# A change to a kernel

A Trainium2 kernel in raw Bass. Each change is traced through the code before it is run; then its result is given, and at the end why.

## The inputs

From the reference program:

~~~python
D_MODEL = 2048
BATCH = 1
SEQ = 512
DEPTH = 1
CTX_LEN = 256
GRID_W = 64
EPS = 1e-6
MIX_W = D_MODEL
HY_W = D_MODEL // 4
MLA_HEADS = 8
MLA_DN = 128
MLA_DR = 64
MLA_DV = 128
MLA_W = MLA_HEADS * MLA_DV
Q_RANK = D_MODEL // 4
KV_RANK = D_MODEL // 8
POOL_W = D_MODEL // 4
POOL_WINDOWS = (2, 4, 8, 16)
N_POOL_GROUPS = len(POOL_WINDOWS)
POOL_GROUP = POOL_W // N_POOL_GROUPS
SHORT_CONV = 3
FILTER_EMB = 33
FILTER_BANDS = (FILTER_EMB - 1) // 2
FILTER_HIDDEN = 64
DECAY_TARGET = 1e-2
FAST_DECAY = 0.3
SLOW_DECAY = 1.5
ROPE_BASE = 10000.0
Q_BLOCK = 128
ATTN_SCALE = (MLA_DN + MLA_DR) ** -0.5
OFF_HY = 0
OFF_HY_G = OFF_HY + 3 * HY_W
OFF_Q = OFF_HY_G + HY_W
OFF_KV = OFF_Q + Q_RANK
OFF_KR = OFF_KV + KV_RANK
OFF_MLA_G = OFF_KR + MLA_DR
OFF_POOL = OFF_MLA_G + MLA_W
OFF_POOL_G = OFF_POOL + POOL_W
N_IN = OFF_POOL_G + POOL_W
kernel_name = "hybrid_hyena_mla_pool_prefix_dit"
~~~

The reference program's inputs, by name, type and shape:

~~~text
x: float32 [1, 512, 2048]
c: float32 [1, 2048]
ctx: float32 [1, 256, 2048]
c_ctx: float32 [2048]
norm_g: float32 [1, 2048]
w_ada: float32 [1, 2048, 6144]
b_ada: float32 [1, 6144]
w_in: float32 [1, 2048, 4928]
hy_conv_w: float32 [1, 3, 1536]
hy_conv_b: float32 [1, 1536]
hf_w1: float32 [1, 33, 64]
hf_b1: float32 [1, 64]
hf_freq: float32 [1, 64]
hf_w2: float32 [1, 64, 64]
hf_b2: float32 [1, 64]
hf_w3: float32 [1, 64, 2048]
hy_bias: float32 [1, 2, 512]
q_norm_g: float32 [1, 512]
w_uq: float32 [1, 512, 1536]
kv_norm_g: float32 [1, 256]
w_ukv: float32 [1, 256, 2048]
w_pool: float32 [1, 4, 128, 128]
pool_scale: float32 [1, 512]
w_out: float32 [1, 2048, 2048]
final_norm_g: float32 [2048]
~~~

## The kernel

This version passes the check below. Parts that the changes do not touch are left out, as marked.

~~~python
import math
from contextlib import ExitStack
import numpy as np
import concourse.bass as bass
from concourse import mybir
F32 = mybir.dt.float32
F32R = mybir.dt.float32r
ALU = mybir.AluOpType
ACT = mybir.ActivationFunctionType
AX = mybir.AxisListType
P = 128
D = 2048
KT = D // P
L = 512
LC = 256
LK = L + LC
EPS = 1e-6
HEADS, DN, DR, DV = 8, 128, 64, 128
SCALE = (DN + DR) ** -0.5
HF = L // 2
P_BSH, P_BSC, P_NG = 0, 16, 32
P_CW, P_CB, P_HB, P_QG, P_KG, P_PS = 48, 84, 96, 104, 108, 110
# ... lines 23 to 25 left out
U_COLS = U_KV + 3 * LK
A_TILES = 5
B_GROUPS = 17
# ... lines 29 to 43 stand in the diff
SIDES = (1, 7, 6, 4, 2, 5, 3)
# ... lines 45 to 57 left out
def backbone(nc, mem, t, out):
    U, UG, at = mem["U"], mem["UG"], mem["at"]
    ident, ones, eps = mem["ident"], mem["ones"], mem["eps"]
    with ExitStack() as ctx:
# ... lines 62 to 68 left out
        mod, scale_bias = alloc("mod", 4 * KT), alloc("scale_bias", KT)
        nrm, small, shift_cols = alloc("nrm", 8), alloc("hy_small", 8), alloc("shift_cols", 8)
        psum = ctx.enter_context(nc.psum_tensor("pp", [P, 8, 512], F32))
        ps = [psum[:, i, :] for i in range(8)]
        AW = A_TILES * P
        FREE = 43.75
        h_hi, h_lo = at("h_hi", FREE, KT * L, F32R), at("h_lo", FREE + 16, KT * L, F32R)
        wb_hi = at("w_hi", FREE + 32, 2 * 1024, F32R)
        wb_raw, wb_lo = at("w_raw", FREE + 36, KW * 1024), at("w_lo", FREE + 36, KW * 1024, F32R)
        TAB, TMP = FREE + 42, FREE + 54
        c_in_place, tmp, rstd, rstd_c = at("c_raw", TAB, KT * LC), at("h_tmp", TAB + 8, 2 * LK), at("rstd", TAB + 11, L), at("rstd_c", TMP, LC)
        a_hi, a_lo = at("a_hi", FREE + 14, 2 * L, F32R), at("a_lo", FREE + 30, 2 * L, F32R)
        spread = at("silu_spread", FREE + 13, 32 * KT)
        shift_x, shift_c = at("shift_x", TMP + 0.5, AW), at("shift_c", TMP + 1.75, 3 * P)
# ... lines 83 to 89 stand in the diff
        inv_hi, inv_raw, inv_lo = at("inv_hi", TAB + 3, L, F32R), at("inv_raw", TAB + 7, L), at("inv_lo", TAB + 7, L, F32R)
        by_time = [at(f"y_by_time{x}", p, L) for x, p in enumerate((TAB + 8, TAB + 10))]
        last_hi, last_raw, last_lo = at("last_hi", 42.75, 256, F32R), at("last_raw", 43.25, 256), at("last_lo", 43.25, 256, F32R)
        T = at("temps", TMP, 5 * L)
# ... lines 94 to 96 left out
        steps_ = at("filter_steps", FREE, 4 * L)
# ... lines 98 to 127 left out
        out_tmp, ss, rs = at("out_tmp", TAB + 16, L), at("row_sums", 24.5, 16), at("row_scale", 24.625, 12)
# ... lines 129 to 131 left out
        gain = UG[:, 4 * L:12 * L].rearrange("p (k f c) -> p k f c", f=2, c=256)[:, :, 1, :]
# ... lines 133 to 141 left out
            return t["w_out"][4 * (2 * half + b) + ((1, 2)[c] if side else (0, 3)[c]), :, :]
# ... lines 143 to 153 stand in the diff
            return T[:, i * L:(i + 1) * L]
        def u(i):
            return U[:, i * L:(i + 1) * L]
        def ug(i):
            return UG[:, i * L:(i + 1) * L]
        def conv_raw(i):
            return ug(4 + i % 4) if i < 8 else (u(12), u(6), u(7), u(12))[i - 8]
# ... lines 161 to 224 left out
        x_in = [sem(f"x_in{i}") for i in range(4)]
        ident_in, cond_in, const = sem("ident_in"), sem("cond_in"), sem("const")
        ada_in = [sem(f"ada_in{s}") for s in range(3)]
        wa_in = [sem(f"wa_in{s}") for s in range(2)]
        wb_in = [sem(f"wb_in{s}") for s in range(KW)]
        gate_in = [sem(f"gate_in{s}") for s in range(2)]
        silu_done = sem("silu_done")
        sq_done, sum_done = sem("sq_done"), sem("sum_done")
        c_in = [sem(f"c_in{i}") for i in range(2)]
        csq, csum_done, row_sums, a_scaled = sem("ctx_sq"), sem("ctx_sum"), sem("weight_row_sums"), sem("a_scaled")
        a_hi_done, a_lo_done = sem("a_hi_done"), sem("a_lo_done")
        root_done = sem("root_done")
        ada_mm, rows_done, comb_mm = sem("ada_mm"), sem("rows_done"), sem("comb_mm")
        mod_done, mod_scale, first_x_in, scaled = sem("mod_done"), sem("mod_scale"), sem("first_x_in"), sem("scaled")
        h_hi_done, h_lo_done = sem("h_hi_done"), sem("h_lo_done")
        wa_hi_done, wa_lo_done = sem("wa_hi_done"), sem("wa_lo_done")
        mmA_done, evA_done = sem("mmA_done"), sem("evA_done")
# ... lines 242 to 256 left out
        by_time_done = sem("by_time_done")
# ... lines 258 to 263 stand in the diff
        nrm_done, nrm_hi, nrm_lo = sem("nrm_done_a"), sem("nrm_hi"), sem("nrm_lo")
# ... lines 265 to 283 left out
        def x_there(eng, k):
            if k == 0:
                eng.wait_ge(first_x_in, 16)
            else:
                eng.wait_ge(x_in[k // 2 % 4], 16 * (k // 8) + 16)
# ... lines 289 to 297 left out
        def _(eng):
            eng.dma_start(first_in[:], t["first"]).then_inc(cond_in, 16)
# ... lines 300 to 307 stand in the diff
                eng.dma_start(c_in_place[:, p * L:(p + 1) * L], t["cT"][:, p * L:(p + 1) * L]).then_inc(c_in[p % 2], 16)
            def load_ada(b):
                if b >= 3:
                    eng.wait_ge(ada_mm, b - 2)
                dst, src = (ada[b % 3][:, 0:2048], t["w_scale"][b]) if b < EARLY else (ada[b % 3][:], t["w_ada"][b - EARLY])
                eng.dma_start(dst, src).then_inc(ada_in[b % 3], 16)
            def load_wa(j):
                if j >= 2:
# ... lines 316 to 334 stand in the diff
                if j in X_STEPS:
# ... lines 336 to 348 left out
            def load_decay(e):
# ... lines 350 to 364 stand in the diff
                slot = n - 2
# ... lines 366 to 395 left out
                if slot == 46:
                    eng.wait_ge(evA_done, 8)
# ... lines 398 to 403 left out
                if slot == 63:
                    eng.wait_ge(pool_done, 4)
                    eng.dma_start(gate_rows_[:], t["b_gate"].to_broadcast([P, D])).then_inc(gate_in[0], 16)
            def load(p, part, signal):
# ... lines 408 to 441 left out
            for n in range(4, 28):
# ... lines 443 to 448 left out
                if n == 9:
                    eng.wait_ge(side_made, 4)
                    eng.wait_ge(mix_lo, 8)
                    eng.dma_start(gain, t["gain"].to_broadcast([P, D]).rearrange("p (k c) -> p k c", c=256)).then_inc(gain_in, 16)
            for i, tok in enumerate(LAST_TOKENS):
# ... lines 454 to 461 left out
                else:
# ... lines 463 to 467 left out
                    eng.dma_start(out[rows, 1536:D], y_block(tok, 3)).then_inc(stored, 16)
            eng.wait_ge(stored, 208)
        @block.gpsimd
        def _(eng):
# ... lines 472 to 490 left out
            for j in range(KT):
# ... lines 492 to 497 left out
                eng.tensor_tensor(hi[:, AW - DR:AW], raw[:, 4 * P:AW - DR], hi[:, 4 * P:AW - DR], ALU.subtract).then_inc(wa_lo_done, 1)
# ... lines 499 to 514 left out
            for i, x in enumerate((prob(0), q_square(0))):
# ... lines 516 to 522 stand in the diff
            def first_side(c):
# ... lines 524 to 528 left out
            for g in range(4):
# ... lines 530 to 546 left out
                eng.wait_ge(pool_done, g + 1)
# ... lines 548 to 554 stand in the diff
                        eng.wait_ge(s_mm, n)
# ... lines 556 to 602 left out
        def _(eng):
            eng.dma_start(feats, t["feats"]).then_inc(feat_in, 16)
            eng.dma_start(mem["ident"][:], t["ident"]).then_inc(ident_in, 16)
            def first_tokens(j):
# ... lines 607 to 610 left out
                eng.wait_ge(mod_scale, j + 1)
                eng.activation(a_hi[:, s * L:(s + 1) * L], x_tile(j), ACT.Copy, scale=mod[:, 4 * j + 2:4 * j + 3]).then_inc(a_hi_done, 1)
                c_there(eng, j)
                eng.activation(lane(c_hi, s, LC, LC), c_tile(j), ACT.Copy, scale=mod[:, 4 * j + 3:4 * j + 4]).then_inc(a_hi_done, 1)
            def token_square(k):
# ... lines 616 to 619 left out
                eng.activation(tmp[:, s * LK:s * LK + L], x_tile(k), ACT.Square).then_inc(sq_done, 1)
            def context_square(k):
                c_there(eng, k)
                if k >= 2:
                    eng.wait_ge(csum_done, k - 1)
                s = k % 2
                eng.activation(tmp[:, s * LK + L:(s + 1) * LK], c_tile(k), ACT.Square).then_inc(csq, 1)
            def token_root(r):
# ... lines 628 to 639 stand in the diff
                eng.activation(rows[:, a:256], ps[7][:, a:256], ACT.Copy).then_inc(rows_done, 1)
            def shift_of(k, at_column):
# ... lines 642 to 648 stand in the diff
                               scale=par[:, P_NG + j:P_NG + j + 1]).then_inc(mod_scale, 1)
                if j >= EARLY:
                    shift_of(j, 0)
            def late_shifts():
                eng.wait_ge(comb_mm, LATE + 1)
                for k in range(EARLY):
                    shift_of(k, 2 * k)
            def rows_of_w(j):
                eng.wait_ge(wa_in[j % 2], 16 * (j // 2) + 16)
                if j >= 2:
                    eng.wait_ge(mmA_done, j - 1)
                eng.activation(lane(wa_hi, j % 2, AW - DR, AW), wa_raw(j)[:, 0:AW - DR], ACT.Copy).then_inc(wa_hi_done, 1)
            eng.wait_ge(cond_in, 16)
            eng.activation(silu_c[:], cond, ACT.Silu).then_inc(silu_done, 1)
            eng.wait_ge(silu_done, 1)
            eng.wait_ge(const, 3)
            eng.activation(spread[:].rearrange("p (k r) -> p k r", r=32)[:, :, 0:2],
                           silu_c[:].rearrange("p (k r) -> p k r", r=2), ACT.Copy).then_inc(silu_done, 1)
# ... lines 667 to 669 left out
            eng.activation(nrm[:, 0:1], eps[:, 0:1], ACT.Sin)
            rows_out(0)
            rows_of_w(0)
            eng.wait_ge(const, 4)
            modulation(0)
# ... lines 675 to 681 stand in the diff
                first_tokens(j + 1)
                if j == 1:
                    sine(1)
                    eng.activation(nrm[:, 0:1], eps[:, 0:1], ACT.Sqrt)
# ... lines 686 to 698 left out
                    token_square(2 * p + 1)
# ... lines 700 to 708 stand in the diff
                eng.wait_ge(wb_in[n % KW], 16 * (n // KW) + 16)
# ... lines 710 to 712 left out
            def convolved(i, bank, signal, count):
                eng.activation(conv_raw(i), bank, ACT.Copy).then_inc(signal, 1)
                eng.wait_ge(signal, count)
                centre(i)
# ... lines 717 to 722 stand in the diff
                eng.activation(U[:, U_KV + i * LK + L:U_KV + (i + 1) * LK],
                               ps[5 + i // 2][:, (i % 2) * LC:(i % 2 + 1) * LC], ACT.Copy).then_inc(evA_done, 1)
            def context_shift(i):
                eng.wait_ge(a_scaled, 3 + i)
                x = U[:, U_KV + i * LK:U_KV + (i + 1) * LK]
                eng.activation(x[:, 0:L], x[:, 0:L], ACT.Identity, bias=shift_cols[:, 2 + i:3 + i], scale=1.0)
                eng.activation(x[:, L:LK], x[:, L:LK], ACT.Identity, bias=shift_cols[:, 5 + i:6 + i], scale=1.0).then_inc(evA_done, 1)
            def evacuate(e):
                bank = ps[e % 2][:]
                eng.wait_ge(tile_mm, e + 1)
                if e < 6 or 10 <= e < 14:
# ... lines 734 to 743 left out
                    if e == 13:
                        eng.activation(conv_raw(i), bank, ACT.Copy).then_inc(ev_done, 1)
# ... lines 746 to 758 left out
            def last_centre():
                eng.wait_ge(conv_done, 11)
                eng.wait_ge(ev_done, 14)
                eng.activation(conv_out(11), conv_raw(11), ACT.Identity, bias=par[:, P_CB + 11:P_CB + 12],
                               scale=par[:, P_CW + 23:P_CW + 24]).then_inc(centre_done, 1)
            def hidden_high():
                eng.wait_ge(mlp_sin, 2)
                eng.activation(h2[0:64, :], sines[1], ACT.Copy).then_inc(mlp_sin, 1)
# ... lines 767 to 798 left out
            def biased(n):
                o = n // 2
                eng.wait_ge(tr_done, 2 * n + 2)
                for c in (2 * (n % 2), 2 * (n % 2) + 1):
                    eng.activation(u(c), u(c), ACT.Copy, scale=par[:, P_HB + 4 * o + c:P_HB + 4 * o + c + 1]).then_inc(bias_done, 1)
# ... lines 804 to 813 left out
            def context_squares():
                eng.wait_ge(y_done, 12)
                eng.wait_ge(evA_done, 8)
# ... lines 817 to 823 stand in the diff
                eng.wait_ge(nrm_done, 2)
                eng.wait_ge(kr_done, 1)
                for i in range(4):
# ... lines 827 to 833 stand in the diff
                eng.wait_ge(kr_done, 2)
                eng.activation(kr_hi[:], k_rope, ACT.Copy).then_inc(kr_cut, 1)
                for i in range(2):
                    eng.activation(kv_hi[:, i * LK:(i + 1) * LK], kv_t(i), ACT.Copy).then_inc(nrm_hi, 1)
# ... lines 838 to 878 left out
            def exp(n):
# ... lines 880 to 883 left out
                eng.activation(prob(n % 3).rearrange("p (a b) -> p a b", a=2), psum[:, 2 * (n % 2):2 * (n % 2) + 2, 0:384], ACT.Exp,
                               bias=st[:, 4 * s + 1:4 * s + 2], scale=SCALE, accum_out=st[:, 4 * s + 2:4 * s + 3]).then_inc(e_done, 1)
# ... lines 886 to 925 left out
            def hold(u, b):
                eng.wait_ge(wo_mm, chunk_of(u, b, 1) + 1)
                for i, x in enumerate((product1 if u == 1 else product7)[b]):
                    eng.activation(x[:], ps[BANKS[u][b] + i][:], ACT.Copy, scale=-1.0).then_inc(held, 1)
            def row_squares(tok, b):
# ... lines 931 to 934 left out
                eng.activation(out_tmp[:], y_block(tok, b), ACT.Square, accum_out=ss[:, 4 * tok + b:4 * tok + b + 1]).then_inc(osq_done, 1)
            def last_root(i):
# ... lines 937 to 939 left out
                eng.activation(rs[:, 3 * tok + 1:3 * tok + 2], ss[:, 4 * tok + 3:4 * tok + 4], ACT.Sqrt, bias=rs[:, 3 * tok:3 * tok + 1],
                               scale=1.0 / D).then_inc(root_done, 1)
            def last_scale(i):
# ... lines 943 to 945 left out
                for b in range(2):
# ... lines 947 to 977 stand in the diff
# ... lines 978 to 982 left out
                if n == 3:
# ... lines 984 to 989 stand in the diff
# ... lines 990 to 1012 left out
                for o in range(2):
# ... lines 1014 to 1018 left out
                    if f == 5:
                        eng.wait_ge(norm_mm, o + 1)
                        eng.activation(small[:, 0:4], ps[7][:, 0:4], ACT.Sqrt, bias=eps[:, 0:1], scale=0.5).then_inc(norm_root, 1)
                    for half, c in ((0, n - TC[o]), (1, n - TC[o] - 4)):
# ... lines 1023 to 1026 left out
                        if c == 1:
# ... lines 1028 to 1033 stand in the diff
                    evacuate(2 * (n // 4))
# ... lines 1035 to 1151 left out
        def _(eng):
# ... lines 1153 to 1157 left out
            eng.memset(ones[:], 1.0).then_inc(const, 1)
            eng.memset(eps[:], EPS).then_inc(const, 1)
# ... lines 1160 to 1163 left out
            def first_tokens(j):
                s = j % 2
                m = mod[:, 4 * j:4 * j + 4]
                eng.wait_ge(a_hi_done, 2 * j + 1)
                eng.scalar_tensor_tensor(out=a_lo[:, s * L:(s + 1) * L], in0=x_tile(j), scalar=m[:, 2:3], in1=a_hi[:, s * L:(s + 1) * L],
                                         op0=ALU.mult, op1=ALU.subtract).then_inc(a_lo_done, 1)
            def first_context(j):
                s = j % 2
                m = mod[:, 4 * j:4 * j + 4]
                eng.wait_ge(a_hi_done, 2 * j + 2)
# ... lines 1174 to 1181 stand in the diff
                    eng.memset(shift_c[:, 3 * P - DR:3 * P], 0.0)
                for dst, x, sh in ((shift_x[:, 0:AW - DR], w[:, 0:AW - DR], mod[:, 4 * j:4 * j + 1]),
                                   (shift_c[:, 0:3 * P - DR], w[:, 2 * P:AW - DR], mod[:, 4 * j + 1:4 * j + 2])):
                    if j == EARLY:
                        ins = eng.tensor_scalar(dst, x, sh, None, ALU.mult)
                    else:
                        eng.wait_ge(row_sums, shifts_of(j) - 1)
                        ins = eng.scalar_tensor_tensor(out=dst, in0=x, scalar=sh, in1=dst, op0=ALU.mult, op1=ALU.add)
                ins.then_inc(row_sums, 1)
            def square_sum(k):
                s = k % 2
                eng.wait_ge(sq_done, k + 1)
                if k == 0:
                    eng.tensor_copy(rstd[:], tmp[:, 0:L]).then_inc(sum_done, 1)
                else:
                    eng.wait_ge(sum_done, k)
                    eng.tensor_tensor(rstd[:], rstd[:], tmp[:, s * LK:s * LK + L], ALU.add).then_inc(sum_done, 1)
            def first_context_sum(k):
                s = k % 2
                eng.wait_ge(csq, k + 1)
                if k == 0:
                    eng.tensor_copy(rstd_c[:], tmp[:, L:LK]).then_inc(csum_done, 1)
                else:
                    eng.wait_ge(csum_done, k)
                    eng.tensor_tensor(rstd_c[:], rstd_c[:], tmp[:, s * LK + L:(s + 1) * LK], ALU.add).then_inc(csum_done, 1)
            def token_reciprocal(r):
# ... lines 1208 to 1229 stand in the diff
                x = U[:, U_KV + i * LK:U_KV + (i + 1) * LK]
                eng.tensor_tensor(x[:, 0:L], x[:, 0:L], rstd[:], ALU.mult)
                eng.tensor_tensor(x[:, L:LK], x[:, L:LK], tmp[:, L:LK], ALU.mult).then_inc(a_scaled, 1)
            def hidden(layer):
                a = arg
                eng.wait_ge(mlp_mm, layer + 1)
                bias = hf[0:64, 128:129] if layer == 0 else hf[0:64, 130:131]
                eng.tensor_scalar(a, ps[6][0:64, :], bias, hf[0:64, 129:130], ALU.add, ALU.mult).then_inc(mlp_arg, 1)
# ... lines 1238 to 1250 left out
            for j in range(KT - 1):
# ... lines 1252 to 1271 left out
                if j >= 12:
                    tokens(2 * j - 24)
                    tokens(2 * j - 23)
# ... lines 1275 to 1283 stand in the diff
            def gate_rows(k):
# ... lines 1285 to 1293 left out
            def gate_rows_done():
                eng.wait_ge(comb_mm, KT + 2)
# ... lines 1296 to 1300 left out
            def neighbour_taps(i):
                src, dst = conv_raw(i), conv_out(i)
                eng.wait_ge(centre_done, i + 1)
                link(eng.scalar_tensor_tensor(out=dst[:, 1:L], in0=src[:, 0:L - 1], scalar=par[:, P_CW + i:P_CW + i + 1],
                                              in1=dst[:, 1:L], op0=ALU.mult, op1=ALU.add))
                eng.scalar_tensor_tensor(out=dst[:, 0:L - 1], in0=src[:, 1:L], scalar=par[:, P_CW + 24 + i:P_CW + 25 + i],
                                         in1=dst[:, 0:L - 1], op0=ALU.mult, op1=ALU.add).then_inc(conv_done, 1)
# ... lines 1308 to 1368 left out
            def butterflies(n):
# ... lines 1370 to 1372 left out
                to = T[:, 0:4 * L].rearrange("p (m x f c) -> p m f x c", m=2, x=2, f=2)
# ... lines 1374 to 1425 left out
            def context_reciprocal(part):
                eng.wait_ge(root_done, 5)
# ... lines 1428 to 1433 left out
            def key_cosine():
                eng.wait_ge(rope_in, 32 + 64)
                eng.wait_ge(evA_done, 8)
# ... lines 1437 to 1461 left out
            def context_low():
                for i in range(2):
                    eng.wait_ge(nrm_hi, i + 1)
                    eng.tensor_tensor(kv_lo[:, i * LK:(i + 1) * LK], kv_t(i), kv_hi[:, i * LK:(i + 1) * LK], ALU.subtract).then_inc(nrm_lo, 1)
# ... lines 1466 to 1584 left out
            def row_mean(i):
# ... lines 1586 to 1589 left out
                eng.tensor_scalar(r, r, 1.0 / D, EPS, ALU.mult, ALU.add).then_inc(row_sum, 1)
            def last_blocks(i):
                tok = LAST_TOKENS[i]
                r = rs[:, 3 * tok:3 * tok + 3]
                eng.wait_ge(root_done, i + 7)
# ... lines 1595 to 1610 left out
            for n in range(4 * B_GROUPS):
# ... lines 1612 to 1623 left out
                if n == 0:
                    tokens(8)
                    tokens(9)
                    scale(10)
                    scale(11)
                    tokens(10)
                    tokens(11)
                    scale(12)
                    scale(13)
                if n == 1:
                    tokens(12)
                    tokens(13)
                    scale(14)
                    scale(15)
# ... lines 1638 to 1645 stand in the diff
                    fixed_low(2)
# ... lines 1647 to 1650 left out
                    eng.tensor_tensor(h2[64:128, :], sines[1], h2[0:64, :], ALU.subtract).then_inc(mlp_sin, 1)
# ... lines 1652 to 1658 stand in the diff
                    if 0 <= f < 4:
# ... lines 1660 to 1682 left out
                if n == 8:
# ... lines 1684 to 1690 stand in the diff
                if n in (36, 37, 38):
# ... lines 1692 to 1716 left out
                if n in (59, 60):
                    eng.wait_ge(root_done, 6)
# ... lines 1719 to 1862 left out
        def _(eng):
            def at_work(n):
                for _ in range(n):
# ... lines 1866 to 1874 stand in the diff
                    if b == 0 and kk == 8:
                        at_work(1)
                        eng.wait_ge(hf_in, 16)
                    strip = kk % 4
                    mm = eng.matmul(ps[7][32 * strip:32 * strip + 32, 256 - n:256], spread[:, 32 * kk:32 * kk + 32],
                                    ada[b % 3][:, kk * n:(kk + 1) * n], start=kk < 4, stop=kk >= KT - 4,
                                    tile_position=(0, 32 * strip))
                mm.then_inc(ada_mm, 1)
            def combine(b):
                eng.wait_ge(rows_done, b + 1)
                if b >= EARLY:
                    eng.matmul(ps[7][:, 0:2], rows[:, 0:P], comb[:], start=True, stop=True)
                eng.matmul(ps[7][:, 2:4], rows[:, P:2 * P], comb[:], start=True, stop=True).then_inc(comb_mm, 1)
# ... lines 1888 to 1907 left out
                return mm
# ... lines 1909 to 1922 stand in the diff
                    eng.wait_ge(feat_in, 16)
# ... lines 1924 to 1930 left out
            eng.wait_ge(silu_done, 2)
            ada_vectors(0)
# ... lines 1933 to 1935 left out
            for j in range(KT):
# ... lines 1937 to 1944 left out
                for i in range(A_TILES):
# ... lines 1946 to 1950 left out
                    if j == 0 and i == 1:
                        combine(1)
                        hidden(1)
# ... lines 1954 to 1973 stand in the diff
                hh, hl = h_hi[:, kk * L:(kk + 1) * L], h_lo[:, kk * L:(kk + 1) * L]
# ... lines 1975 to 1979 left out
            def half_chunk(n, part):
# ... lines 1981 to 1985 left out
                if c == 0:
                    if g:
                        eng.wait_ge(ev_done, 2 * g - 1 + part)
                    else:
                        eng.wait_ge(evA_done, 1 + part)
# ... lines 1991 to 2005 left out
            def taps(o, l):
# ... lines 2007 to 2013 left out
                else:
                    eng.wait_ge(evA_done, 5)
                    eng.wait_ge(root_done, 4)
# ... lines 2017 to 2044 left out
            def gate_sums():
# ... lines 2046 to 2050 left out
                mm.then_inc(comb_mm, 1)
# ... lines 2052 to 2106 left out
            def unturned(n):
                eng.wait_ge(by_time_done, 2 * n + 2)
                eng.wait_ge(f_done, 4 * (n // 2) + 4)
                for c in range(2):
                    for times in range(4):
                        a = times % 2 * 256 + c * P
                        mm = eng.transpose(ps[2 + 2 * (n % 2) + c][:, times * P:(times + 1) * P], by_time[times // 2][:, a:a + P], ident[:])
# ... lines 2114 to 2119 stand in the diff
                        taps(o, f)
# ... lines 2121 to 2136 left out
                if n == 44:
                    eng.wait_ge(nsum_done, 3)
                    for x in (sum_hi, sum_lo):
                        eng.matmul(ps[4][:], ones[:].bitcast(F32R), x[:, 0:L], start=x is sum_hi, stop=x is not sum_hi)
                        mm = eng.matmul(ps[5][:, 0:LC], ones[:].bitcast(F32R), x[:, L:LK], start=x is sum_hi, stop=x is not sum_hi)
                    mm.then_inc(sum_mm, 1)
                if n == 57:
                    eng.wait_ge(nsum_done, 6)
                    for x in (sum_hi, sum_lo):
# ... lines 2146 to 2151 stand in the diff
            def both(hi, lo, a, n, rows=slice(None)):
# ... lines 2153 to 2342 left out
        def at(name, tile, cols, dt=F32):
            return nc.alloc_sbuf_tensor_at(name, [P, cols], dt, offset=base + int(tile * 2048))
        mem["at"], mem["UG"], mem["U"] = at, alloc("UG", KT * L), alloc("U", U_COLS)
        backbone(nc, mem, t, out)
def layout(inputs):
# ... lines 2348 to 2351 left out
    par = np.concatenate([
        cols(b_ada[:D], 16), cols(b_ada[D:2 * D], 16), cols(f["norm_g"][0], 16),
        cols(f["hy_conv_w"][0], 36), cols(f["hy_conv_b"][0], 12), cols(f["hy_bias"][0], 8),
        cols(f["q_norm_g"][0], 4), cols(f["kv_norm_g"][0], 2), cols(f["pool_scale"][0], 4)], axis=1)
# ... lines 2356 to 2358 left out
    k_rope = w_in[:, o_kr:o_kr + DR]
    first = [tile(0), tile(P), tile(o_kv), tile(o_kv + P), k_rope]
    rest = ([tile(i * P) for i in range(2, 8)] + [tile(o_mg + i * P) for i in range(4)]
# ... lines 2362 to 2372 stand in the diff
    fours = np.concatenate([np.arange(0, HF, 2), np.arange(1, HF, 2)])
    waves = [fn(np.outer(2 * np.arange(HF) + odd, w))[:, mirror] for fn in (np.cos, np.sin) for odd in (0, 1)]
    rows = [m[mirror if i % 2 else fours] for i, m in enumerate(waves)]
    tables = np.concatenate([m[i * P:(i + 1) * P, 0:256 if odd else P] for odd, m in zip((0, 1, 0, 1), rows) for i in range(2)]
                            + [m.T[0:P][:, fours] for m in waves[::2]]
                            + [m[1::2, 0:P] for m in waves[1::2]], axis=1)
    f32 = np.float32
    order = np.concatenate([2 * fours, 2 * mirror + 1])
# ... lines 2381 to 2398 left out
        at = np.concatenate([np.arange(8), np.arange(L - 8, L)])
# ... lines 2400 to 2440 left out
~~~

## The check

Each version is built for the chip and then run in the instruction-level simulator with its race detector on. The run must end, and the outputs must be finite and agree with the reference within bounds. A version can fail by a data race, a semaphore race, a deadlock, NaN or inf, wrong values, a read of memory that it has not written, or a refusal by the build. The simulator fills memory that was never written with NaN and refuses most reads of bytes that still belong to an earlier tile. The race detector takes semaphore waits and drains, with what follows from them, as order. Queue order serves between TensorE's matmuls and transposes, except in the row-tile case below; on another engine it does not order a compute instruction's write after an earlier compute instruction's read, whatever the distance. It also counts as data races, when nothing orders them, two engines on one PSUM bank and 32-partition quadrant, reads included; two matmuls from different row tiles of one tiling mode into one bank and quadrant; and two Pool instructions in which different Q7 cores both read or both write the same 16 partitions, the cores being counted from each operand's start partition. A wait on an engine's compute instruction covers its earlier compute instructions. Most reads of SBUF or PSUM bytes last written under another tensor's name are refused, padding included.

## Change 1, to the kernel above

~~~diff
--- before.py
+++ after.py
@@ -29,15 +29,17 @@
 CH = 4
 KW = 3
 TF, TC = (4, 20), (9, 25)
-NEIGHBOURS = (2, 2, 8, 8, 10, 10, 18, 19, 26, 26, 30, 34)
+NEIGHBOURS = (5, 6, 8, 8, 10, 10, 18, 19, 26, 26, 30, 34)
 GATES = 39
 INVERSE, UNTURNED = (6, 9), (7, 10)
 X_STEPS = (0, 2, 4, 5, 7, 8, 9, 10)
-EARLY, LATE = 2, 13
-def block_of(k):
-    return k + (k >= LATE)
+EARLY, LATE = 2, KT
 def shifts_of(k):
-    return (k + 1 if k >= LATE else LATE - 1 + k if k < EARLY else k - 1)
+    return (KT - 1 + k if k < EARLY else k - 1)
+def place_of(k):
+    return (k - EARLY) % KT
+def block_at(p):
+    return (p + EARLY) % KT
 CHUNKS = [(1, 0, 0), (1, 1, 0), (1, 0, 1), (1, 1, 1)] + [(u, b, c) for u, b in (
     (7, 0), (6, 0), (4, 0), (2, 0), (2, 1), (7, 1), (6, 1), (4, 1), (5, 0), (5, 1), (3, 0), (3, 1)) for c in range(2)]
 BANKS = {1: (0, 2), 2: (0, 2), 7: (4, 0), 4: (4, 0), 6: (6, 2), 5: (6, 2), 3: (6, 2)}
@@ -83,7 +85,6 @@
         rows = at("mod_rows", TMP + 2.5, 256)
         ada = [at(f"ada_raw{s}", p, 4096) for s, p in enumerate((16, 24, FREE + 32))]
         wa_raw_ = at("wa_raw", 32, 2 * AW)
-        wa_first = at("wa_first", FREE + 25, EARLY * AW)
         c_hi, c_lo = at("hc_hi", 34.5, 2 * LC, F32R), at("hc_lo", 35.5, 2 * LC, F32R)
         wa_hi, wa_lo = at("wa_hi", 36.5, 2 * AW, F32R), at("wa_lo", 39, 2 * AW, F32R)
         fwd_hi, fwd_raw, fwd_lo = at("fwd_hi", TAB, 1536, F32R), at("fwd_raw", TAB + 4, 1536), at("fwd_lo", TAB + 4, 1536, F32R)
@@ -143,11 +144,11 @@
         def w_sum(u, b, c):
             return w_sums[4 * SUMS.index(u) + 2 * b + c, :, :]
         def x_tile(k):
-            return UG[:, bass.ts(k, L)]
+            return UG[:, bass.ts(place_of(k), L)]
         def c_tile(k):
             return c_in_place[:, bass.ts(k, LC)]
         def wa_raw(j):
-            return (wa_first if j < EARLY else wa_raw_)[:, (j % 2) * AW:(j % 2 + 1) * AW]
+            return wa_raw_[:, (j % 2) * AW:(j % 2 + 1) * AW]
         def lane(x, s, n=1024, pitch=1024):
             return x[:, s * pitch:s * pitch + n]
         def tmp_of(i):
@@ -258,6 +259,7 @@
         i_mm, bias_done, y_done = sem("i_mm"), sem("bias_done"), sem("y_done")
         step, pool_step = sem("dve_step_p"), sem("pool_step_p")
         rope_in, wq_in, wk_in, wv_in = x_in[1], x_in[3], first_x_in, sem("value_w_in")
+        shifted_in = silu_done
         nsq_done, nsum_done, sum_mm = sem("norm_sq_done"), sem("norm_sum_done"), sem("norm_sum_mm")
         swap_in, gate_cut = sem("swap_in"), sem("gate_cut")
         kr_done, kr_cut = sem("kr_done"), sem("kr_cut")
@@ -300,8 +302,9 @@
             def load_x(p):
                 if p >= 4:
                     eng.wait_ge(sq_done, 2 * p - 6)
-                a = p * 1024 if p else L
-                eng.dma_start(UG[:, a:(p + 1) * 1024], t["xT"][:, a:(p + 1) * 1024]).then_inc(x_in[p % 4], 16)
+                a, n = (2 * p, 2) if p else (1, 1)
+                to = place_of(a) * L
+                eng.dma_start(UG[:, to:to + n * L], t["xT"][:, a * L:(a + n) * L]).then_inc(x_in[p % 4], 16)
             def load_c(p):
                 if p >= 2:
                     eng.wait_ge(csq, 2 * p - 2)
@@ -316,19 +319,17 @@
                     eng.wait_ge(wa_lo_done, j - 1)
                 if j >= EARLY + 2:
                     eng.wait_ge(row_sums, shifts_of(j - 2))
-                eng.dma_start(wa_raw(j)[:, 0:AW - DR], t["wa"][j, :, :]).then_inc(wa_in[j % 2], 16)
+                eng.dma_start(wa_raw(j)[:, 0:AW - DR], t["wa"][j % KT, :, :]).then_inc(wa_in[j % 2], 16)
             eng.dma_start(ada[0][:, 0:1024], t["w_scale"][0, :, 0:1024]).then_inc(ada_in[0], 16)
             eng.dma_start(ada[0][:, 1024:2048], t["w_scale"][0, :, 1024:2048]).then_inc(hf_in, 16)
             load_wa(0)
-            eng.dma_start(UG[:, 0:L], t["xT"][:, 0:L]).then_inc(first_x_in, 16)
+            eng.dma_start(x_tile(0), t["xT"][:, 0:L]).then_inc(first_x_in, 16)
             load_c(0)
             load_ada(1)
             load_x(0)
             load_wa(1)
             for j in range(2, KT):
-                if j == LATE:
-                    load_ada(LATE)
-                load_ada(block_of(j))
+                load_ada(j)
                 if j % 2 == 0:
                     load_c(j // 2)
                 load_wa(j)
@@ -350,15 +351,18 @@
                 eng.dma_start(decay(e), t["decay"][e % 5, :, :]).then_inc(dec_in[e % 2], 16)
             def load_w3(o):
                 eng.dma_start(w3_raw[:], t["w3"][o, :, :]).then_inc(w3_in, 16)
+            load_ada(LATE)
             eng.wait_ge(ada_mm, KT - 1)
             for n in range(KW):
                 load_b(n)
             load_decay(0)
             load_decay(1)
+            load_wa(KT)
             eng.wait_ge(scaled, 4)
             load_w3(0)
             eng.wait_ge(a_lo_done, 2 * KT)
             eng.wait_ge(csum_done, KT)
+            load_wa(KT + 1)
             eng.dma_start(fwd_raw[:], t["tables"][:, 0:1536]).then_inc(tab_in, 16)
             for n in range(KW, 4 * B_GROUPS):
                 load_b(n)
@@ -516,7 +520,7 @@
                 hi = sum_hi[:, 0:L if i else LK]
                 eng.wait_ge(nsum_done, 3 * i + 1)
                 if i:
-                    eng.wait_ge(sum_mm, 4)
+                    eng.wait_ge(sum_mm, 5)
                 eng.tensor_copy(hi, x).then_inc(nsum_done, 1)
                 eng.wait_ge(nsum_done, 3 * i + 2)
                 eng.tensor_tensor(sum_lo[:, 0:L if i else LK], x, hi, ALU.subtract).then_inc(nsum_done, 1)
@@ -548,7 +552,7 @@
                 if g in SUM_POOLS:
                     sum_transfer(len(SUM_SLOTS) + SUM_POOLS.index(g))
             chunk_done(eng, 65)
-            eng.wait_ge(sum_mm, 5)
+            eng.wait_ge(sum_mm, 6)
             for g in (1, 2, 3, 0):
                 if g == 0:
                     for i, n in enumerate(SUM_STEPS):
@@ -628,12 +632,13 @@
                 eng.wait_ge(sum_mm, r + 1)
                 eng.activation(tmp[:, r * LC:(r + 1) * LC], ps[7][:, 256:512], ACT.Sqrt, bias=eps[:, 0:1], scale=1.0 / D).then_inc(root_done, 1)
             def tokens(k):
-                if k >= KT - 2:
+                if k >= KT - EARLY:
                     eng.wait_ge(mmA_done, KT + 2)
+                    eng.wait_ge(mod_done, shifts_of(block_at(k)))
                 eng.wait_ge(scaled, k + 1)
-                s = k % 2
+                s, j = k % 2, block_at(k)
                 eng.activation(h_hi[:, bass.ts(k, L)], tmp[:, s * LK:s * LK + L], ACT.Identity,
-                               bias=mod[:, 4 * k:4 * k + 1], scale=1.0).then_inc(h_hi_done, 1)
+                               bias=mod[:, 4 * j:4 * j + 1], scale=1.0).then_inc(h_hi_done, 1)
             def rows_out(b):
                 eng.wait_ge(ada_mm, b + 1)
                 a = P if b < EARLY else 0
@@ -642,7 +647,7 @@
                 eng.activation(mod[:, 4 * k:4 * k + 2], ps[7][:, at_column:at_column + 2], ACT.Identity,
                                bias=par[:, P_BSH + k:P_BSH + k + 1], scale=1.0).then_inc(mod_done, 1)
             def modulation(j):
-                eng.wait_ge(comb_mm, block_of(j) + 1)
+                eng.wait_ge(comb_mm, j + 1)
                 if j in (11, 12):
                     eng.wait_ge(sum_mm, j - 10)
                 eng.activation(mod[:, 4 * j + 2:4 * j + 4], ps[7][:, 2:4], ACT.Identity, bias=scale_bias[:, j:j + 1],
@@ -675,7 +680,7 @@
             first_tokens(0)
             sine(0)
             for j in range(KT - 1):
-                rows_out(block_of(j + 1))
+                rows_out(j + 1)
                 if j == 0:
                     rows_of_w(1)
                 modulation(j + 1)
@@ -700,9 +705,6 @@
                 if j >= 12:
                     tokens(2 * j - 24)
                     tokens(2 * j - 23)
-                if j + 2 == LATE:
-                    rows_out(LATE)
-                    late_shifts()
                 if j + 2 < KT:
                     rows_of_w(j + 2)
             def chunk_high(n):
@@ -717,6 +719,17 @@
             def centre(i):
                 eng.activation(conv_out(i), conv_raw(i), ACT.Identity, bias=par[:, P_CB + i:P_CB + i + 1],
                                scale=par[:, P_CW + 12 + i:P_CW + 13 + i]).then_inc(centre_done, 1)
+            def shift_columns():
+                eng.wait_ge(sum_mm, 4)
+                eng.activation(shift_cols[:], ps[7][:, 256:264], ACT.Copy).then_inc(root_done, 1)
+            def first_shifts():
+                eng.wait_ge(root_done, 4)
+                eng.wait_ge(evA_done, 5)
+                for i in range(2):
+                    eng.activation(conv_raw(i), conv_raw(i), ACT.Identity, bias=shift_cols[:, i:i + 1], scale=1.0).then_inc(shifted_in, 1)
+                for i in range(2):
+                    eng.wait_ge(shifted_in, 3 + i)
+                    centre(i)
             def context(i):
                 eng.wait_ge(mmA_done, KT + 2)
                 eng.activation(U[:, U_KV + i * LK:U_KV + i * LK + L], ps[2 + i][:], ACT.Copy)
@@ -817,7 +830,7 @@
                 for i in range(2):
                     eng.activation(prob(i), kv_t(i), ACT.Square).then_inc(nsq_done, 1)
             def context_root():
-                eng.wait_ge(sum_mm, 4)
+                eng.wait_ge(sum_mm, 5)
                 eng.activation(prob(1)[:, 0:L], ps[4][:], ACT.Sqrt, bias=eps[:, 0:1], scale=1.0 / 256)
                 eng.activation(prob(1)[:, L:LK], ps[5][:, 0:LC], ACT.Sqrt, bias=eps[:, 0:1], scale=1.0 / 256).then_inc(root_done, 1)
             def query_squares():
@@ -827,7 +840,7 @@
                     eng.wait_ge(ev_done, 23 + i)
                     eng.activation(q_square(i), q_t(i), ACT.Square).then_inc(nsq_done, 1)
             def query_root():
-                eng.wait_ge(sum_mm, 5)
+                eng.wait_ge(sum_mm, 6)
                 eng.activation(tb, ps[4][:], ACT.Sqrt, bias=eps[:, 0:1], scale=1.0 / 512).then_inc(root_done, 1)
             def context_high():
                 eng.wait_ge(comb_mm, KT + 2)
@@ -947,31 +960,29 @@
                     eng.activation(y_block(tok, b), y_block(tok, b), ACT.Copy, scale=rs[:, 3 * tok + 2:3 * tok + 3]).then_inc(fin_act, 1)
             chunk_high(0)
             eng.wait_ge(sum_mm, 3)
-            eng.activation(shift_cols[:], ps[7][:, 256:264], ACT.Copy).then_inc(root_done, 1)
+            eng.activation(tmp[:, L:LK], ps[7][:, 0:256], ACT.Sqrt, bias=eps[:, 0:1], scale=1.0 / D).then_inc(root_done, 1)
             tokens(6)
             tokens(7)
-            eng.wait_ge(root_done, 3)
             for i in range(2):
                 eng.wait_ge(a_scaled, i + 1)
-                eng.activation(conv_raw(i), ps[i][:], ACT.Identity, bias=shift_cols[:, i:i + 1], scale=1.0).then_inc(evA_done, 1)
+                eng.activation(conv_raw(i), ps[i][:], ACT.Copy).then_inc(evA_done, 1)
             for n in range(4 * B_GROUPS):
                 if n and n % 4 == 0:
                     evacuate(2 * (n // 4) - 1)
                 if n + 1 < 4 * B_GROUPS:
                     chunk_high(n + 1)
                 if n == 0:
-                    eng.activation(tmp[:, L:LK], ps[7][:, 0:256], ACT.Sqrt, bias=eps[:, 0:1], scale=1.0 / D).then_inc(root_done, 1)
-                    for k in range(8, 12):
-                        tokens(k)
+                    tokens(8)
+                    tokens(9)
+                    rows_out(LATE)
+                    hidden_high()
+                    tokens(10)
+                    tokens(11)
                 if n == 1:
                     tokens(12)
                     tokens(13)
-                    eng.wait_ge(evA_done, 2)
-                    for i in range(2):
-                        centre(i)
-                if n == 0:
-                    hidden_high()
                 if n == 2:
+                    late_shifts()
                     tokens(14)
                     tokens(15)
                     filter_weights(0)
@@ -984,6 +995,8 @@
                     eng.wait_ge(tab_in, 32)
                     eng.activation(last_hi[:], last_raw[:], ACT.Copy)
                     eng.activation(fwd_hi[:], fwd_raw[:], ACT.Copy).then_inc(fixed_hi, 1)
+                if n == 3:
+                    shift_columns()
                 if n in (TF[0] + 3, TF[1] + 3):
                     evacuate(2 * (n // 4))
                 if n == TF[1] - 2:
@@ -1028,6 +1041,8 @@
                             odd_parts(m)
                         if c == 4:
                             product_high(m)
+                if n == 4:
+                    first_shifts()
                 if n in (37, 38, 39):
                     context_shift(n - 37)
                 if n % 4 == 3 and n not in (TF[0] + 3, TF[1] + 3):
@@ -1174,8 +1189,8 @@
                 eng.scalar_tensor_tensor(out=lane(c_lo, s, LC, LC), in0=c_tile(j), scalar=m[:, 3:4], in1=lane(c_hi, s, LC, LC),
                                          op0=ALU.mult, op1=ALU.subtract).then_inc(a_lo_done, 1)
             def shifted(j):
-                w = wa_raw(j)
-                eng.wait_ge(wa_in[j % 2], 16 * (j // 2) + 16)
+                w, load = wa_raw(j), j + KT if j < EARLY else j
+                eng.wait_ge(wa_in[j % 2], 16 * (load // 2) + 16)
                 eng.wait_ge(mod_done, shifts_of(j))
                 if j == EARLY:
                     eng.memset(shift_x[:, AW - DR:AW], 0.0)
@@ -1208,22 +1223,22 @@
                 eng.wait_ge(root_done, r + 1)
                 link(eng.reciprocal(rstd[:, r * LC:(r + 1) * LC], tmp[:, r * LC:(r + 1) * LC]))
             def scale(k):
-                s = k % 2
+                s, j = k % 2, block_at(k)
                 if k >= 2:
                     eng.wait_ge(h_lo_done, k - 1)
-                eng.scalar_tensor_tensor(out=tmp[:, s * LK:s * LK + L], in0=x_tile(k), scalar=mod[:, 4 * k + 2:4 * k + 3],
+                eng.scalar_tensor_tensor(out=tmp[:, s * LK:s * LK + L], in0=x_tile(j), scalar=mod[:, 4 * j + 2:4 * j + 3],
                                          in1=rstd[:], op0=ALU.mult, op1=ALU.mult).then_inc(scaled, 1)
             def tokens(k):
-                s = k % 2
+                s, j = k % 2, block_at(k)
                 eng.wait_ge(scaled, k + 1)
                 eng.wait_ge(h_hi_done, k + 1)
-                eng.scalar_tensor_tensor(out=h_lo[:, bass.ts(k, L)], in0=tmp[:, s * LK:s * LK + L], scalar=mod[:, 4 * k:4 * k + 1],
+                eng.scalar_tensor_tensor(out=h_lo[:, bass.ts(k, L)], in0=tmp[:, s * LK:s * LK + L], scalar=mod[:, 4 * j:4 * j + 1],
                                          in1=h_hi[:, bass.ts(k, L)], op0=ALU.add, op1=ALU.subtract).then_inc(h_lo_done, 1)
             def normed(i):
                 eng.wait_ge(mmA_done, KT + i)
                 eng.tensor_tensor(ps[i][:], ps[i][:], rstd[:], ALU.mult).then_inc(a_scaled, 1)
             def context_factor():
-                eng.wait_ge(root_done, 4)
+                eng.wait_ge(root_done, 3)
                 link(eng.reciprocal(tmp[:, L:LK], tmp[:, L:LK]))
             def context_normed(i):
                 eng.wait_ge(evA_done, 3 + i)
@@ -1275,9 +1290,6 @@
                 if j >= 11:
                     scale(2 * j - 22)
                     scale(2 * j - 21)
-                if j + 2 == LATE:
-                    for k in range(EARLY):
-                        shifted(k)
             def chunk_low(n):
                 eng.wait_ge(wb_hi_done, n + 1)
                 eng.tensor_tensor(lane(wb_lo, n % KW), lane(wb_raw, n % KW), lane(wb_hi, n % 2), ALU.subtract).then_inc(wb_lo_done, 1)
@@ -1638,8 +1650,8 @@
                 if n == 2:
                     tokens(14)
                     tokens(15)
-                    for i in range(2):
-                        neighbour_taps(i)
+                    for k in range(EARLY):
+                        shifted(k)
                 if n == 3:
                     fixed_low(0)
                 if n == 13:
@@ -1652,7 +1664,7 @@
                 if n == 3:
                     fixed_low(1)
                 for i in range(12):
-                    if NEIGHBOURS[i] == n and n not in (2, 8, 18, 30, 34):
+                    if NEIGHBOURS[i] == n and n not in (5, 6, 8, 18, 30, 34):
                         neighbour_taps(i)
                 for o in range(2):
                     f = n - TF[o]
@@ -1684,7 +1696,7 @@
                     neighbour_taps(2)
                     neighbour_taps(3)
                 for i in range(12):
-                    if NEIGHBOURS[i] == n and n in (18, 30, 34):
+                    if NEIGHBOURS[i] == n and n in (5, 6, 18, 30, 34):
                         neighbour_taps(i)
                 if n == 35:
                     context_factor()
@@ -1866,9 +1878,11 @@
                     eng.matmul(ps[5][:, 0:P], ones[:], ones[:], start=True, stop=True)
             def ada_vectors(b):
                 if b:
-                    eng.wait_ge(mod_scale, b - (b > LATE))
+                    eng.wait_ge(mod_scale, b)
                 if b > EARLY:
-                    eng.wait_ge(mod_done, b - EARLY + (EARLY - 1) * (b > LATE))
+                    eng.wait_ge(mod_done, b - EARLY)
+                if b == LATE:
+                    eng.wait_ge(root_done, 3)
                 eng.wait_ge(ada_in[b % 3], 16 * (b // 3) + 16)
                 n = P if b < EARLY else 256
                 for kk in range(KT):
@@ -1909,14 +1923,16 @@
             def square_sums(r):
                 eng.wait_ge(sum_done, KT)
                 eng.matmul(ps[7][:, 256:512], ones[:], rstd[:, r * LC:(r + 1) * LC], start=True, stop=True).then_inc(sum_mm, 1)
+            def context_square_sums():
+                eng.wait_ge(csum_done, KT)
+                eng.wait_ge(root_done, 2)
+                eng.matmul(ps[7][:, 0:256], ones[:], rstd_c[:], start=True, stop=True).then_inc(sum_mm, 1)
             def shift_columns():
                 eng.wait_ge(row_sums, KT)
-                eng.wait_ge(csum_done, KT)
-                eng.wait_ge(root_done, 2)
                 for i in range(8):
                     w = shift_x[:, i * P:(i + 1) * P] if i < 5 else shift_c[:, (i - 5) * P:(i - 4) * P]
-                    eng.matmul(ps[7][:, 256 + i:257 + i], w, ones[:, 0:1], start=True, stop=True)
-                eng.matmul(ps[7][:, 0:256], ones[:], rstd_c[:], start=True, stop=True).then_inc(sum_mm, 1)
+                    mm = eng.matmul(ps[7][:, 256 + i:257 + i], w, ones[:, 0:1], start=True, stop=True)
+                mm.then_inc(sum_mm, 1)
             def hidden(layer):
                 if layer == 0:
                     eng.wait_ge(cond_in, 16)
@@ -1954,20 +1970,15 @@
                     if i == 0 and j + 1 < KT:
                         if j in (11, 12):
                             eng.wait_ge(root_done, j - 10)
-                        ada_vectors(block_of(j + 1))
-                    if j + 2 == LATE and i == 3:
-                        eng.wait_ge(root_done, 2)
-                        ada_vectors(LATE)
+                        ada_vectors(j + 1)
                     if i == 1 and 0 < j < KT - 1:
-                        combine(block_of(j + 1))
-                    if j + 2 == LATE and i == 4:
-                        combine(LATE)
+                        combine(j + 1)
                     if i == 1 and j in (10, 11):
                         square_sums(j - 10)
                     if j == KT - 1 and i < 2:
                         mm.then_inc(mmA_done, 1)
                         if i == 1:
-                            shift_columns()
+                            context_square_sums()
                 mm.then_inc(mmA_done, 1)
             def products(n, k, i):
                 kk = (n % CH) * CH + k
@@ -2114,6 +2125,8 @@
                     mm.then_inc(i_mm, 1)
             for n in range(4 * B_GROUPS):
                 half_chunk(n, 0)
+                if n == 0:
+                    ada_vectors(LATE)
                 for o in range(2):
                     f = n - TF[o]
                     if 0 <= f < 4:
@@ -2146,6 +2159,10 @@
                         mm = eng.matmul(ps[4][:], ones[:].bitcast(F32R), x[:, 0:L], start=x is sum_hi, stop=x is not sum_hi)
                     mm.then_inc(sum_mm, 1)
                 half_chunk(n, 1)
+                if n == 1:
+                    combine(LATE)
+                if n == 3:
+                    shift_columns()
                 for o in range(2):
                     if n - TC[o] == INVERSE[1]:
                         inverse(2 * o + 1)
@@ -2362,11 +2379,12 @@
             + [tile(i * P) for i in range(8, 12)] + [tile(o_hg + i * P) for i in range(4)]
             + [tile(o_mg + i * P) for i in range(4, 8)] + [tile(o_q + i * P) for i in range(4)]
             + [tile(o_pool + i * P) for i in range(4)] + [tile(o_pg + i * P) for i in range(4)])
+    rest = [np.roll(x, -EARLY * P, axis=0) for x in rest]
     wa = np.concatenate(first, axis=1).reshape(KT, P, A_TILES * P - DR)
     wb = np.concatenate(rest, axis=1).reshape(CH, CH, P, B_GROUPS, 256).transpose(3, 0, 2, 1, 4)
     ss = np.stack([w_ada[:, :D].reshape(KT, P, KT, P), w_ada[:, D:2 * D].reshape(KT, P, KT, P)], axis=3)
     late = np.stack([w_ada[:, :P].reshape(KT, P, P), w_ada[:, P:2 * P].reshape(KT, P, P)], axis=2)[:, :, None]
-    blocks = np.concatenate([ss[:, :, EARLY:LATE], late, ss[:, :, LATE:]], axis=2)
+    blocks = np.concatenate([ss[:, :, EARLY:], late], axis=2)
     gate = w_ada[:, 2 * D:]
     w = np.pi * (2 * np.arange(HF) + 1) / (2.0 * L)
     mirror = np.concatenate([np.arange(0, HF, 2), np.arange(HF - 1, 0, -2)])
~~~

### Trace

1. The hunks, in order.
 - NEIGHBOURS 0 and 1 move to steps 5 and 6. LATE becomes 16. `block_of` goes; `place_of` and `block_at` arrive.
 - `wa_first` is dropped, and `wa_raw` uses the two slots at tile 32.
 - `x_tile` is rotated in UG. `shifted_in` is an alias of `silu_done`.
 - The loads of x, wa and ada change, with extra loads wa 16 and 17.
 - Pool waits on `sum_mm` become 5 and 6.
 - ACT: `tokens`, `modulation`, new `shift_columns` and `first_shifts`, roots renumbered, late work moved to n = 0 to 4.
 - DVE: `shifted(0)` and `shifted(1)` move to n = 2, `scale` and `tokens` use the block number, and `context_factor` waits 3.
 - PE: `ada_vectors(LATE)` at n = 0, `combine(LATE)` at n = 1, `shift_columns` at n = 3.
 - Layout: weights rolled by 256 rows, late block last.

2. x placement. `place_of(0)=14`, `place_of(1)=15`, `place_of(2)=0`, `place_of(15)=13`. `load_x(0)` has a=1, n=1 and goes to tile 15; `load_x(1)` takes blocks 2 and 3 to tiles 0 and 1; `load_x(7)` takes 14 and 15 to tiles 12 and 13. No pair wraps. Position k of h is block k+2 mod 16, read from UG tile k as before. `np.roll(x, -256)` puts weight row block k+2 at position k. `wa` is not rolled, and the first products use `x_tile(j)` by true block. The values agree.

3. Modulation blocks. `ss[:, :, EARLY:]` has 14 blocks and `late` is the 15th, so b=16 reads index 14. ada[1] holds b = 1, 4, ..., 16; the sixth load gives 96, and the wait is `16*(16//3)+16` = 96. `load_ada(16)` waits `ada_mm` 14, so block 13 has left that slot. The next wait, `ada_mm` 15, frees ada[2] (tiles 75.75 to 83.75) before `load_b` writes `w_raw` from 79.75. This closes.

4. `ada_vectors(16)` on ps[7]. It waits `mod_scale` 16 (modulations 0 to 15), `mod_done` 14 (blocks 2 to 15) and `root_done` 3, which is the context Sqrt that reads ps[7][:, 0:256]. So the bank is free. ACT next reads it in `rows_out(16)` after `ada_mm` 17. `combine(16)` waits `rows_done` 17, and `late_shifts` waits `comb_mm` 17. PE `shift_columns` waits `row_sums` 16, which passes through `mod_done` 16 and so through both late reads. ACT reads columns 256:264 after `sum_mm` 4. The bank has one engine at a time.

5. Does `spread` survive? It lies at FREE+13, one tile, which is h_hi tile 13. The writer is ACT `tokens(13)` at n = 1, and ACT met `ada_mm` 17 in `rows_out(LATE)` at n = 0. Positions 8 to 12 do not touch it. Closed. a_hi covers h_hi tiles 14 and 15, guarded by `mmA_done` KT+2.

6. Shift values for tokens. `tokens(13)` uses block 15, whose shift ACT wrote itself. The chain `mod_done` 14, then PE `ada_vectors(16)`, then `ada_mm` 17 orders it. `tokens(12)` uses block 14, ordered the same way. Earlier ones follow through `ada_vectors(b)`, which waits `mod_done` b-2. For k = 14 and 15, `mod_done` 15 and 16 are waited for directly; two late increments take the count from 14 to 16. DVE reads after `h_hi_done`.

7. wa 16 and 17. Slot 0 receives loads 0, 2, ..., 14, then 16: nine, 144. `shifted(0)` waits `16*(16//2)+16` = 144; `shifted(1)` the same in slot 1. `load_wa(16)` waits `wa_lo_done` 15 and `row_sums` 13, `load_wa(17)` waits `row_sums` 14, so blocks 14 and 15 were used. `j % KT` selects tiles 0 and 1. `shifts_of(0)`=15 and `shifts_of(1)`=16 chain `row_sums` 14, 15, 16.

8. Life of shift_x and shift_c, now to PE n = 3. They share space with T at tiles 98.25 to 100.25. ACT reaches work after `shift_columns` in n = 3 only with `sum_mm` 4; that includes `evacuate(0)`. The first filter taps, on PE at n = 4, come after. The place of the filter weights' high part, written at n = 2, is left out.

9. Counts. `sum_mm`: 1, 2 tokens, 3 context, 4 shift columns, 5 at n = 44, 6 at n = 57. The changed waits match. `root_done`: 1, 2, 3 context, 4 shift columns, 5, 6; last roots still start at 7. `silu_done` has 2, and `first_shifts` brings 3 and 4, for which `centre` waits. PE's wait for 2 was met long before. Nothing meets a wrong increment.

10. Cycle check. ACT n = 0 waits for PE after `half_chunk(0, 0)`, whose banks are free by `evA_done` 1 and whose tokens 0 to 3 exist. ACT n = 2 waits `comb_mm` 17, after `half_chunk(1, 1)`, which needs positions up to 7. DVE n = 2 waits for `tokens(15)` on ACT, then `late_shifts` is already past. PE n = 3 needs those row sums; ACT n = 3 has already issued `fwd_hi` before it waits. No cycle appears in the printed lines.

11. `centre_done`. `evacuate(0)` runs at ACT n = 3 and `evacuate(1)` at the start of n = 4, both apparently through `convolved`, so centres 2 and 3 give counts 1 and 2 before `first_shifts` gives 3 and 4. `neighbour_taps(0)` waits only `centre_done` 1. Is conv_raw(0) or conv_out(0) read too early? The wait alone does not order it. Another wait may: ACT issues `chunk_high(6)` in n = 5, after `first_shifts` of n = 4, and `chunk_low(6)` waits `wb_hi_done` 7. If DVE converts chunk n+1 in step n, as ACT does, `neighbour_taps(0)` in n = 5 stands behind it, and a wait on an engine's compute instruction covers its earlier compute instructions. The DVE lines that open the step are left out.

12. Reuse of ug(4) by conv_raw(4). It is evacuated at ACT n = 7, after the taps at DVE n = 5; the guard is left out, though the order of `conv_done` increments is still 0, 1, 2. Taps 2 and 3 at n = 8 wait for 3 and 4, which follow centres 2 and 3. These are sound.

13. In-place shift. Conv_raw(0) was written before `evA_done` 2, and `first_shifts` waits 5; `shift_cols` comes by `root_done` 4. The bias is added before the convolution, so edge values are unchanged from before. SBUF operands on ACT are legal.

14. Weighing. No printed line fails. The riskiest access is `neighbour_taps(0)` against `centre(0)`, with a count met by other centres; `chunk_low` waiting on `wb_hi_done` is what closes it, if it runs one chunk ahead. Otherwise it is a data race, unless a wait in the left-out lines orders it. The placement at steps 5 and 6, one step after `first_shifts`, fits the closing case, so a pass is the likelier forecast.

Verdict before the run: it passes the check (chance of passing: 66 in 100).

### Result

The version passed the check. It also gave the right result on a Trainium2 chip.

## Why change 1 passed

A near version failed with a data race:

~~~text
RaceCondition: Single-core race (core 0)
READ(mod) without proper synchronization with prior op WRITE(mod) which is Activation instruction #160, but this READ is only synchronized with Activation instructions through #158.
Prior Instruction I-1379 : ACT Activation wait:S[comb_mm]>=17 out=[dt.float32@mod_set:[[64, 128], [1, 2]]] in=[dt.float32@pp_set+3584:[[4096, 128], [1, 2]], dt.float32@first_in_set+163:[[279, 128], [1, 1]], 1, 0] func=ActivationFunctionType.Identity  update:S[mod_done]++1
[cut]
~~~

From that version to this one:

~~~diff
--- before.py
+++ after.py
@@ -633,6 +633,7 @@
                 eng.activation(tmp[:, r * LC:(r + 1) * LC], ps[7][:, 256:512], ACT.Sqrt, bias=eps[:, 0:1], scale=1.0 / D).then_inc(root_done, 1)
             def tokens(k):
-                if k >= KT - 2:
+                if k >= KT - EARLY:
                     eng.wait_ge(mmA_done, KT + 2)
+                    eng.wait_ge(mod_done, shifts_of(block_at(k)))
                 eng.wait_ge(scaled, k + 1)
                 s, j = k % 2, block_at(k)
~~~

The easiest break was the shift of block 0. `late_shifts()` now runs on ACT at `n == 2`, immediately before `tokens(14)`, and `block_at(14)` is 0, so `bias=mod[:, 4 * j:4 * j + 1]` reads what `shift_of(0, 0)` has just written.

The near version's message names that writer: output `mod_set` from column 0, two columns, input `pp_set+3584` (7 × 512, column 0 of `ps[7]`), wait `comb_mm` 17. The reader is not printed; ACT's `tokens(14)` is likely. Its synchronization reached #158, not #160.

The two versions differ in effect by one line, since `KT - EARLY` is 14, as `KT - 2` was: `eng.wait_ge(mod_done, shifts_of(block_at(k)))`. It waits for 15 before block 0 and 16 before block 1, after 14 earlier shifts.

The deciding rule is the check's, confirmed by the message: queue position on ACT does not make a result visible. The Trainium skill's VectorE page agrees, reporting a stale ScalarE accumulator output used as the next op's `scale`. Here the second late shift stands between, so harm on a chip is unclear and not run.

Tokens 12 and 13 are covered by `ada_vectors(LATE)`, which waits `mod_done` 14, followed by `rows_out(LATE)`.

The trace in hindsight. The forecast was right. Step 6 decided it: it noted that for k = 14 and 15 `mod_done` 15 and 16 "are waited for directly", and the near run shows that this wait is needed.

Recounted and holding: 96 for `ada_in`, 144 for both `wa_in` slots, `sum_mm` up to 6, `root_done` 4 for the shift columns.

Step 11 rested on left-out lines, the DVE opening of each step and the body of `evacuate`; step 12 on an unseen guard, step 8 on an unseen placement. The result settles for the check that none of these fails. The final step ranked `neighbour_taps(0)` as riskiest, though the near version failed on `mod`.

To carry over. When a rotation or deferral brings an ACT write of a bias column just before the ACT instruction that reads it, check for a semaphore wait whose count reaches that very write, and recount it in the new order.
